# A change to a kernel

A Trainium2 kernel in raw Bass. Each change is traced through the code before it is run; then its result is given, and at the end why.

## The inputs

From the reference program:

~~~python
D_MODEL = 1024
BATCH = 1
SEQ = 512
DEPTH = 1
FOX_HEADS = 4
FOX_HEAD_DIM = D_MODEL // 16
RET_HEADS = 4
RET_HEAD_DIM = D_MODEL // 16
GDN_HEADS = 4
GDN_HEAD_DIM = D_MODEL // 8
FOX_WIDTH = FOX_HEADS * FOX_HEAD_DIM
RET_WIDTH = RET_HEADS * RET_HEAD_DIM
GDN_WIDTH = GDN_HEADS * GDN_HEAD_DIM
D_MIX = FOX_WIDTH + RET_WIDTH + GDN_WIDTH
Q_BLOCK = 128
RET_CHUNK = 128
GDN_CHUNK = 64
CONV_WIDTH = 4
RET_ANGLE_BASE = 10000.0
N_GROUPS = 4
EXPERTS_PER_GROUP = 8
TOP_K_EXPERTS = 2
EXPERT_FF = D_MODEL // 4
NORM_EPS = 1e-6
IN_SPLITS = (FOX_WIDTH, FOX_WIDTH, FOX_WIDTH, FOX_HEADS,
             RET_WIDTH, RET_WIDTH, RET_WIDTH, RET_WIDTH,
             GDN_WIDTH, GDN_WIDTH, GDN_WIDTH, GDN_WIDTH, GDN_HEADS, GDN_HEADS)
D_IN = sum(IN_SPLITS)
kernel_name = "hybrid_fox_retnet_gdn_hmoe"
F32 = jnp.float32
~~~

The reference program's inputs, by name, type and shape:

~~~text
x: float32 [1, 512, 1024]
norm1_w: float32 [1, 1024]
w_in: float32 [1, 1024, 3852]
fox_forget_bias: float32 [1, 4]
gdn_conv_w: float32 [1, 4, 1536]
gdn_a_log: float32 [1, 4]
gdn_dt_bias: float32 [1, 4]
gdn_norm_w: float32 [1, 128]
w_out: float32 [1, 1024, 1024]
norm2_w: float32 [1, 1024]
router_group_w: float32 [1, 1024, 4]
router_group_b: float32 [1, 4]
router_expert_w: float32 [1, 1024, 32]
router_expert_b: float32 [1, 4, 8]
expert_w1: float32 [1, 4, 8, 1024, 256]
expert_w3: float32 [1, 4, 8, 1024, 256]
expert_w2: float32 [1, 4, 8, 256, 1024]
final_norm_w: float32 [1024]
~~~

## The kernel

This version passes the check below. Parts that the changes do not touch are left out, as marked.

~~~python
from contextlib import ExitStack
import math
import numpy as np
import concourse.bass as bass
from concourse import mybir
F32 = mybir.dt.float32
F32R = mybir.dt.float32r
BF16 = mybir.dt.bfloat16
I32 = mybir.dt.int32
U32 = mybir.dt.uint32
ACT = mybir.ActivationFunctionType
ALU = mybir.AluOpType
AX_X = mybir.AxisListType.X
P = 128
D = 1024
S = 512
T = S // P
KC = D // P
# ... lines 19 to 22 left out
EPS = 1e-6
# ... lines 24 to 36 left out
GROUPS = [("n", "zb", GZ + 260, 260), ("n", "fv", FV, 260),
          ("t", "v0", GV, 256), ("t", "v1", GV + 256, 256), ("t", "k0", GK, 256), ("t", "k1", GK + 256, 256),
          ("t", "q0", GQ, 256), ("t", "q1", GQ + 256, 256),
# ... lines 40 to 44 left out
OUTB = [(0, 512), (512, 256), (768, 256)]
# ... lines 46 to 69 left out
    AFTER[18 + _i].append(("lv", 0, _i))
AFTER[23] += [("dec", 2), ("dec", 3), ("decx", 2)]
AFTER[24] += [("fin", 0), ("prep", 2), ("prep", 3)]
AFTER[25].append(("xt", 1))
for _i in range(LEVELS - 1):
    AFTER[25 + _i].append(("lv", 1, _i))
AFTER[26].append(("silu",))
AFTER[29] += [("lv", 1, LEVELS - 1), ("fin", 1)]
FOX = [(u // T, u % T) for u in range(NH // 2 * T)]
NFOX = len(FOX)
KSTEPS = NFOX + 2
WS = {1: 1, 3: 2, 5: 3}
OO = {0: 0, 2: 1, 4: 2, 6: 3}
RS = {0: (0, 0), 1: (0, 2), 3: (2, 0), 4: (2, 2)}
RO = {2: 0, 5: 1}
RT = {3: 0, 6: 1}
MT = [4, 5, 6, 7, 2, 3]
# ... lines 87 to 93 stand in the diff
            a += [("y", g // 2, n) for n in range(T if kind == "n" else 2)]
        for task in AFTER[g]:
            if task[0] == "vt":
                b.append(task)
            elif task[0] == "gcum":
                b.append(task)
            elif task[0] in ("ss", "ssT"):
                b.append(task)
            elif task[0] == "kt":
                b.append(task)
            elif task[0] == "prep":
                b += [(n, task[1]) for n in ("bB", "KK", "QK")]
            elif task[0] == "xt":
                b += [("XT", 2 * task[1]), ("XT", 2 * task[1] + 1)]
            elif task[0] == "lv":
                _, pr, lv = task
                b += [("Y", 2 * pr, lv), ("Y", 2 * pr + 1, lv)]
# ... lines 111 to 143 left out
BANK = {}
for _base, _order in ((0, ORDER_A), (4, ORDER_B)):
    _uses, _at, _held = [0] * 4, 0, None
    for _name in _order:
# ... lines 148 to 150 left out
        BANK[_name] = (_base + _b, _uses[_b])
# ... lines 152 to 155 left out
CONST = {}
_at = 0
for _name, _n in [("ident", P), ("eps", 1), ("eps128", 1), ("ones", P), ("iota", CAP), ("tok1", T), ("thr", 8),
# ... lines 159 to 162 left out
NCONST = _at
NSTAY = CONST["tri"][0]
def constant_table():
# ... lines 166 to 202 left out
    put("eps", np.full((P, 1), EPS))
    put("eps128", np.full((P, 1), EPS * P))
    return c
def build(nc, consts, x, n1w, w_in, foxb, convw, alog, dtb, gnw, w_out, n2w, rgw, rgb, rew, reb,
          ew1, ew3, ew2, fnw, out):
    KB = 1024
# ... lines 209 to 212 left out
    RM = R2 + 29 * KB
    R7 = RM + 16 * KB
    R8 = R7 + 12 * KB
    R9 = R8 + 12 * KB
    R5 = R9 + 20 * KB
    R4 = R5 + 8 * KB
    R3 = R4 + 20 * KB
    with ExitStack() as ctx:
        def at(name, shape, offset, dt=F32):
            return nc.alloc_sbuf_tensor_at(name, shape, dt, offset=BASE + offset)
        def sem(name):
            return ctx.enter_context(nc.semaphore(name))
        arena = ctx.enter_context(nc.sbuf_tensor("arena", [P, (229344 - BASE) // 4 - 16], F32))
        CT = at("CT", [P, NCONST], C0)
        def const(name, *dims):
            a, n = CONST[name]
            v = CT[:, a:a + n]
            return v if not dims else v.rearrange(dims[0], **dims[1])
        tri, ident, strict = const("tri"), const("ident"), const("strict")
        maskb = const("negmask").bitcast(BF16)
        ones, eps = const("ones"), const("eps")
        nM = const("nM", "p (l n) -> p l n", dict(l=LEVELS - 1))
        id64 = const("id64")
        dm = const("dm", "p (h n) -> p h n", dict(h=NH))
        cosT = const("cos", "p (t n) -> p t n", dict(t=T))
        sinT = const("sin", "p (t n) -> p t n", dict(t=T))
# ... lines 239 to 245 stand in the diff
        PGN = at("PGN", [P, P], q0 + 480)
        assert q0 + 480 + 512 <= R1
        hHi = at("hHi", [P, KC, S], R1, F32R)
        hLo = at("hLo", [P, KC, S], R1 + 16 * KB, F32R)
        gsz = HK * WMAX * 4
        late = (GR - 1) % 3, (GR - 1) % 2
        raw = [at(f"raw{i}", [P, HK, WMAX], R2 + (0 if i == late[0] else 3 + (i - late[0]) % 3) * gsz) for i in range(3)]
        whi = [at(f"whi{i}", [P, HK, WMAX], R2 + (1 if i == late[1] else 3) * gsz, F32R) for i in range(2)]
        wlo = [at(f"wlo{i}", [P, HK, WMAX], R2 + (2 if i == late[1] else 6) * gsz, F32R) for i in range(2)]
        assert 3 * gsz <= 16 * KB
        assert 7 * gsz <= 29 * KB
        X0 = at("X0", [P, T, D], RM)
        mix = at("mix", [P, T, D], RM)
        rq = at("rq", [P, T, 256], R7)
        rk = at("rk", [P, T, 256], R7 + 4 * KB)
        rv = at("rv", [P, T, 256], R7 + 8 * KB)
        oret = at("oret", [P, T, 256], R7)
        osq = at("osq", [P, T, 256], R7 + 4 * KB)
        fqT = at("fqT", [P, 2, S], R8)
# ... lines 265 to 271 stand in the diff
        cacc = [at(f"cacc{i}", [P, S], R9 + (8 + 2 * i) * KB) for i in range(2)]
        vS = [at(f"vS{i}", [P, S], R9 + (12 + 2 * i) * KB) for i in range(2)]
        nrm = [at(f"nrm{i}", [P, S], (R4 if i < 4 else R5) + 2 * (i % 4) * KB) for i in range(8)]
        sst = nrm[0]
        rtmp = [at(f"rtmp{i}", [P, T, NH, 32], R9 + (8 + 2 * i) * KB) for i in range(4)]
        FX = [R9 + (8 + 2 * i) * KB for i in range(6)] + [R1 + (20 + 2 * i) * KB for i in range(6)]
        Sx = [[at(f"Sx{i}{j}", [P, S], FX[j + 2 * i]) for j in range(2)] for i in range(2)]
        Pf = [[at(f"Pf{i}{j}", [P, S], FX[6 + j + 2 * i]) for j in range(2)] for i in range(2)]
        PT = [[at(f"PT{i}{j}", [P, T, P], FX[(4 if i == 0 else 10) + j]) for j in range(2)] for i in range(2)]
        small = at("small", [P, 1024], R9 + 16 * KB)
        attnT = at("attnT", [P, T, NH, P], R5)
        def pair(name, slot):
            return [at(f"{name}{i}", [P, NH, P], R4 + (slot * 2 + i) * 2 * KB) for i in range(2)]
        Nm, Xm, Um, Ym, Dm = (pair(n, i) for i, n in enumerate(("Nm", "Xm", "Um", "Ym", "Dm")))
        two = lambda a: a.rearrange("p (a b) n -> p a b n", a=2)
        gb01 = at("gb01", [P, 2, 2, 2, P], R9 + 12 * KB)
        gB = [gb01[:, 0], gb01[:, 1]] + [mix[:, 2 * i:2 * i + 2, 0:256].rearrange("p a (b n) -> p a b n", b=2) for i in range(2)]
        def compact(a, n):
# ... lines 290 to 302 left out
        gsq = [at(f"gsq{t}", [P, NH, P], R3 + (8 + 2 * t) * KB) for t in range(T)]
        sm0 = -(-(R2 + 7 * gsz) // 32) * 32
        keep = at("keep", [P, 136], sm0)
        assert sm0 + 544 <= RM
        ssx, rx = keep[:, 0:4], keep[:, 4:8]
        egl = keep[:, 8:24]
        mx, nmx, rs, ri = keep[:, 24:40], keep[:, 40:56], keep[:, 56:72], keep[:, 72:88]
        ssn, rn, ssx4 = keep[:, 88:104], keep[:, 104:120], keep[:, 120:136]
        def sml(a, n):
            return small[:, a:a + n]
        GAB = sml(0, 32).rearrange("p (t n) -> p t n", t=T)
        FFT = sml(32, 16).rearrange("p (t n) -> p t n", t=T)
        z8 = sml(48, 32).rearrange("p (t n) -> p t n", t=T)
        az, e8, dd, sv, qv, hv = (sml(80 + 32 * i, 32).rearrange("p (t n) -> p t n", t=T) for i in range(6))
        eb, beta, gg, ea = sml(272, 16), sml(288, 16), sml(304, 16), sml(320, 4)
        cum = sml(336, 48)
        _, egc, tl, etl, bgc, sp8 = sml(384, 16), sml(400, 16), sml(416, 16), sml(432, 16), sml(448, 16), sml(464, 32)
# ... lines 320 to 325 stand in the diff
        free = [sem(f"free{i}") for i in range(8)]
        s_const = sem("s_const"); s_const2 = sem("s_const2"); s_n1 = sem("s_n1"); s_cw = sem("s_cw"); s_par = sem("s_par")
        s_x = [sem(f"s_x{t}") for t in range(T)]
        raw_full = [sem(f"raw_full{i}") for i in range(3)]
        whi_done = sem("whi_done"); wlo_done = sem("wlo_done"); half_used = sem("half_used")
        ssx_done = sem("ssx_done"); xn_done = sem("xn_done"); hhi_done = sem("hhi_done")
        act_self = sem("act_self"); dve_self = sem("dve_self"); pool_self = sem("pool_self")
        tap0_done = sem("tap0_done"); silu_done = sem("silu_done")
        z_in = sem("z_in"); gexp_in = sem("gexp_in"); gexp_done = sem("gexp_done"); gates_done = sem("gates_done")
        cum_done = sem("cum_done"); rows_done = sem("rows_done"); cexp_done = sem("cexp_done")
        vb_done = sem("vb_done"); s_bw = sem("s_bw"); s_cB = sem("s_cB"); s_gB = [sem(f"s_gB{t}") for t in range(T)]; xe_done = sem("xe_done")
        sq_done = sem("sq_done"); root_done = sem("root_done"); ss_read = sem("ss_read"); kt_done = sem("kt_done")
        d_raw = sem("d_raw"); d_exp = sem("d_exp"); ds_ready = sem("ds_ready")
        di_ready = sem("di_ready"); qg_ready = sem("qg_ready")
        uinit = sem("uinit")
        y_copied = sem("y_copied")
        rot_done = sem("rot_done")
# ... lines 343 to 346 left out
        def psum(name):
            return pb[BANK[name][0]]
# ... lines 349 to 358 left out
        def wait_full(e, name):
            b, n = BANK[name]
            e.wait_ge(full[b], n + 1)
        def wait_read(e, name):
            b, n = BANK[name]
            e.wait_ge(free[b], n + 1)
        def release(ins, name):
            return ins.then_inc(free[BANK[name][0]], 1)
        tcol = {"v0": 8, "v1": 10, "k0": 4, "k1": 6, "q0": 0, "q1": 2}
        CONVN = {"v0": 0, "v1": 2, "k0": 4, "k1": 6, "q0": 8, "q1": 10}
        x2 = at("x2", [P, T, D], R3)
# ... lines 370 to 376 left out
        fnb = at("fnb", [P, D], W3_AT[1])
# ... lines 378 to 382 left out
        w2 = [at(f"w2_{i}", [P, 2, 2 * D], W2_AT[i]) for i in range(3)]
        xT = at("xT", [P, KC, P], 161 * KB)
        xg = [at(f"xg{i}", [P, D], R3 + (16 + 4 * i) * KB) for i in range(3)]
        oy0 = C0 + -(-NSTAY * 4 // 32) * 32
        oy = [at(f"oy{i}", [P, D], oy0 + 4 * i * KB) for i in range(3)]
        assert oy0 + 12 * KB <= q0
# ... lines 389 to 404 left out
        yt = [at(f"yt{i}", [P, 2, D], W1_AT[2] + 8 * KB * i) for i in range(T)]
        jk = at("jk", [P, D], W1_AT[0])
        selT = at("selT", [P, S], W1_AT[0] + 4 * KB)
        zt = at("zt", [P, D], R3 + 32 * KB)
# ... lines 409 to 421 left out
        h2d = nc.dram_tensor("h2d", [S, D], F32, kind="Internal")
        yd = nc.dram_tensor("yd", [2 * S, D], F32, kind="Internal")
# ... lines 424 to 428 left out
        rf_done = sem("rf_done"); one_set = sem("one_set"); pass_done = sem("pass_done"); rw_ready = sem("rw_ready"); lg_used = sem("lg_used"); ssp_done = sem("ssp_done"); ssp_sum = sem("ssp_sum"); r2_done = sem("r2_done")
# ... lines 430 to 447 left out
        def passes(e, unit, start, stop=None):
            start(0)
            e.wait_ge(route_done, 1)
            n = e.value_load(npi[0:1, 0:1], min_val=1, max_val=S // CAP)
            with e.Fori(0, n) as p:
                for u in range(PAIRS):
                    unit(p, u)
                if stop is not None:
                    stop(p)
                e.sem_inc(pass_done, 1)
                with e.If(p + 1 < n):
                    start(p + 1)
            return n
        def col(a, q):
            return a[:, bass.ds(q, 1)] if not isinstance(q, int) else a[:, q:q + 1]
        block = ctx.enter_context(nc.Block())
        @block.sync
        def _(sp):
# ... lines 466 to 473 stand in the diff
                    sp.wait_ge(wlo_done, g - 2)
                _, _, _, chunks, c0, w, _ = GRANULES[g]
                src = w_in[0] if g < GR_IN else w_out[0]
                sp.dma_start(part(raw[g % 3], g),
                             src[chunks[0] * P:(chunks[-1] + 1) * P, c0:c0 + w].rearrange("(c p) n -> p c n", p=P)
                             ).then_inc(raw_full[g % 3], 16)
            granule(0)
            for t in range(2, T):
# ... lines 482 to 488 stand in the diff
                             (PRB[:, 0:NG], rgb[0:1, :].broadcast_to([P, NG])),
                             (PRB[:, NG:], reb.rearrange("a g e -> a (g e)").broadcast_to([P, NE])),
                             (PGN[:, :], gnw[0:1, :].broadcast_to([P, P]))):
                sp.dma_start(dst, src).then_inc(s_par, 16)
            def rows_out():
                sp.wait_ge(rows_done, 1)
                sp.dma_start(cbd.ap()[0], rowsF).then_inc(s_bw, 16)
                sp.dma_start(cbd.ap()[1], rowsG).then_inc(s_bw, 16)
            def keys_in():
                for h in range(NH):
                    sp.dma_start(cB8[:, h, :].rearrange("p (t n) -> p t n", t=T),
                                 cbd.ap()[0:1].rearrange("o (t h) p -> o h t p", h=NH)[:, h].broadcast_to([P, T, P])
                                 ).then_inc(s_cB, 16)
            def rows_in(t):
                sp.dma_start(gB[t], cbd.ap()[1:2, NH * t:NH * (t + 1), :].rearrange("o (a b) n -> o a b n", a=2).broadcast_to([P, 2, 2, P])
                             ).then_inc(s_gB[t], 16)
# ... lines 505 to 510 stand in the diff
                    sp.wait_ge(s_bw, 32)
                    for h in range(2, NH):
                        wait_full(sp, ("vt", h))
                if 13 <= g < 13 + T:
                    rows_in(g - 13)
                if g == 19:
                    keys_in()
                if 4 <= g < 12:
                    sp.dma_start(yd.ap().rearrange("(a p) d -> a p d", p=P)[g - 4], zt[:, :]).then_inc(s_zero, 16)
            sp.wait_ge(mixg_done, NH)
            for t in range(T):
                sp.dma_start(x2[:, t, :], x[0, t * P:(t + 1) * P, :]).then_inc(s_x2, 16)
            sp.dma_start(n2p[:, :], n2w[0].rearrange("(c p) -> p c", p=P),
                         allow_slow_non_contiguous=True).then_inc(s_rw, 16)
            sp.dma_start(rw[:, :, 0:NG], rgw[0].rearrange("(c p) g -> p c g", p=P)).then_inc(s_rw, 16)
            sp.dma_start(rw[:, :, NG:], rew[0].rearrange("(c p) g -> p c g", p=P)).then_inc(s_rw, 16)
            def load_w1(u):
                sp.dma_start(w1[u % 4][:, :, :], w1v[u]).then_inc(w1_full[u % 4], 16)
# ... lines 529 to 587 left out
            sp.dma_start(fnb[:, :], fnw.rearrange("(a d) -> a d", a=1).broadcast_to([P, D])).then_inc(s_fn, 16)
# ... lines 589 to 597 left out
        def _(pe):
            order = {0: list(ORDER_A), 1: list(ORDER_B)}
            def begin(name):
                b, n = BANK[name]
                assert order[b // 4].pop(0) == name, name
                if n:
                    pe.wait_ge(free[b], n)
                return pb[b]
            def end(ins, name):
                ins.then_inc(full[BANK[name][0]], 1)
            def granule(g, ready=None, between=None):
# ... lines 609 to 611 left out
                for b in range(T if kind == "n" else 2):
# ... lines 613 to 615 left out
                    ps = begin(name) if at == 0 else psum(name)
                    if g == 0:
                        wait_read(pe, ("xT", b, 0))
                        wait_read(pe, ("xT", b, 1))
# ... lines 620 to 633 left out
                    if at == parts - 1:
                        end(m, name)
# ... lines 636 to 639 left out
            def four(name, f):
                ps = begin(name)
# ... lines 642 to 644 left out
                end(m, name)
            def blocks(name, f, parts=(UP, DN)):
                ps = begin(name)
# ... lines 648 to 650 left out
                end(m, name)
            def mm(o, l, r):
                return pe.matmul(o, l, r, start=True, stop=True)
            def task(k):
# ... lines 655 to 658 left out
                elif k[0] == "gcum":
                    pe.wait_ge(gates_done, 1)
                    ps = begin(k)
                    mm(ps[:, 0:16], tri, gg)
                    mm(ps[:, 16:32], ones, gg)
                    pe.matmul(ps[:, 32:48], tri, lf, start=True, stop=False)
                    pe.matmul(ps[:, 32:48], ones, lfc, start=False, stop=True)
                    mm(ps[0:16, 64:192], gg, tri)
                    pe.matmul(ps[0:16, 192:320], lf, tri, start=True, stop=False)
                    end(pe.matmul(ps[0:16, 192:320], lfc, ones, start=False, stop=True), k)
                elif k[0] == "ss":
                    ps = begin(k)
                    for h in range(NH):
                        pe.wait_ge(sq_done, NH * k[1] + h + 1)
                        m = mm(ps[32 * h:32 * h + 32, :], ones[:, 0:32], nrm[NH * k[1] + h][:, :])
                    end(m, k)
# ... lines 675 to 680 left out
                elif k[0] == "prep":
# ... lines 682 to 684 left out
                    four(("bB", t), lambda h, o: mm(o, br[:, 4 * t + h:4 * t + h + 1].broadcast_to([P, P]), ident))
                    four(("KK", t), lambda h, o: mm(o, kT[:, h, tk], kT[:, h, tk]))
                    four(("QK", t), lambda h, o: mm(o, kT[:, h, tk], qT[:, h, tk]))
                elif k[0] == "xt":
                    for t in (2 * k[1], 2 * k[1] + 1):
                        pe.wait_ge(uinit, t + 1)
                        blocks(("XT", t), lambda h, r, o: mm(o, Uc[t % 2][r, h, :], id64[r, :]))
                elif k[0] == "lv":
                    _, pr, lv = k
                    for i in range(2):
                        t = 2 * pr + i
                        wait_read(pe, ("Xp", t, lv - 1) if lv else ("XT", t))
                        if lv < LEVELS - 1:
                            blocks(("Y", t, lv), lambda h, r, o: mm(o, Nm[i][r, h, r], Xc[i][r, h, :]))
                        else:
                            blocks(("Y", t, lv), lambda h, r, o: mm(o, Nm[i][UP, h, DN], Xc[i][UP, h, :]), (DN,))
                    if lv:
                        for i in range(2):
                            blocks(("UT", 2 * pr + i, lv), lambda h, r, o: mm(o, Xc[i][r, h, :], id64[r, :]))
                    for i in range(2):
                        t = 2 * pr + i
                        wait_read(pe, ("Y", t, lv))
                        if lv:
                            wait_read(pe, ("UT", t, lv))
                        if lv < LEVELS - 1:
                            blocks(("Xp", t, lv), lambda h, r, o: mm(o, Uc[i][r, h, :], Yc[i][r, h, :]))
                        else:
                            blocks(("Up", t, lv), lambda h, r, o: mm(o, Yc[i][DN, h, :], Um[i][DN, h, DN]), (UP,))
                elif k[0] == "fin":
                    for i in range(2):
                        t = 2 * k[1] + i
                        wait_read(pe, ("Up", t, LEVELS - 1))
                        pe.wait_ge(kt_done, NH)
                        four(("wT", t), lambda h, o: mm(o, kbg[:, t, h, :], Um[i][:, h, :]))
                        four(("u0", t), lambda h, o: mm(o, Um[i][:, h, :], vb[:, t, h, :]))
            zb = zt[:, :].bitcast(BF16)
            def warm(n):
# ... lines 722 to 741 stand in the diff
                    task(k)
            for i in range(4):
                src = rq if i < 2 else rk
                pe.wait_ge(rot_done, 1 if i < 2 else 2)
                four(("rT", i), lambda t, o: pe.transpose(o, src[:, t, (i % 2) * P:(i % 2 + 1) * P], ident))
            pe.wait_ge(y_copied, 6)
            for k in range(KSTEPS):
                if k < NFOX:
                    pr, t = FOX[k]
                    w = (t + 1) * P
                    two = [begin(("fS", k, i)) for i in range(2)]
                    for i in range(2):
                        hp = slice(i * HD, (i + 1) * HD)
                        pe.matmul(two[i][:, 0:w], fqT[hp, pr, t * P:(t + 1) * P], fkT[hp, pr, 0:w], start=True, stop=False)
                    for i in range(2):
                        end(pe.matmul(two[i][:, t * P:w], maskb[:, P:2 * P], maskb[:, 0:P], start=False, stop=True), ("fS", k, i))
                if k in WS:
                    n = WS[k]
                    wait_read(pe, ("Sp", n - 1))
                    four(("wS", n), lambda h, o: mm(o, kbg[:, n, h, :], St[:, h, :]))
                if k in OO:
                    n = OO[k]
                    name = ("o", n)
                    ps = begin(name)
# ... lines 766 to 773 left out
                    end(m, name)
                    if n < T - 1:
                        four(("Sp", n), lambda h, o: mm(o, ktail[:, n, h, :], vb[:, n, h, :]))
                if k in RS:
# ... lines 778 to 780 left out
                    for j in (j0, j0 + 1):
                        pair_banks = [begin(("rS", n + i, j)) for i in range(2)]
                        for i in range(2):
                            hp = slice(i * HD, (i + 1) * HD)
                            end(mm(pair_banks[i][:, 0:PW[j]], rkT[hp, n // 2, j * P:(j + 1) * P], rqT[hp, n // 2, j * P:S]),
                                ("rS", n + i, j))
                if k in RO:
                    pr = RO[k]
                    name = ("rO", pr)
                    ps = begin(name)
# ... lines 791 to 798 left out
                    end(m, name)
# ... lines 800 to 803 left out
                if 1 <= k <= NFOX:
                    pr, t = FOX[k - 1]
                    for i in range(2):
                        name = ("fT", k - 1, i)
                        pe.wait_ge(pf_ready, 2 * k - 1 + i)
                        ps = begin(name)
                        for j in range(t + 1):
                            m = pe.transpose(ps[:, j * P:(j + 1) * P], Pf[(k - 1) % 2][i][:, j * P:(j + 1) * P], ident)
                        end(m, name)
                if k >= 2:
# ... lines 814 to 817 left out
                    ps = begin(name)
# ... lines 819 to 823 left out
                    end(m, name)
# ... lines 825 to 845 left out
            def logits(n, i):
                c = out_chunks(n)[i]
                ps = begin(("lg",)) if c == 0 else psum(("lg",))
# ... lines 849 to 855 left out
            def turn_last(t):
                wait_read(pe, ("y", NIN + NOUT - 1, t))
                for i, c in enumerate((KC - 2, KC - 1)):
                    name = ("hT", c) if t < T - 1 else ("hTl",)
                    ps = begin(name) if t == 0 or (t == T - 1 and i == 0) else psum(name)
                    at = t * P if t < T - 1 else i * P
                    m = pe.transpose(ps[:, at:at + P], x2[:, t, c * P:(c + 1) * P], ident)
                    if t == T - 2 or (t == T - 1 and i == 1):
                        end(m, name)
            def last_logits():
# ... lines 866 to 872 left out
                end(m, ("lg",))
# ... lines 874 to 891 left out
            ps = begin(name)
            for t in range(T):
# ... lines 894 to 896 left out
                if t < T - 1:
                    pe.matmul(ps[:, (t + 1) * NE:T * NE], onesb[:, :],
                              Mb[:, t * NE:(t + 1) * NE].unsqueeze(1).broadcast_to([P, T - 1 - t, NE]),
# ... lines 900 to 903 left out
            end(m, name)
# ... lines 905 to 943 left out
            def unit(p, u):
# ... lines 945 to 950 left out
                for c in range(KC):
                    for e in range(2):
                        r = slice(e * CAP, (e + 1) * CAP)
                        m = pe.matmul(pb[3][r, 0:FF], xT[:, c, r], w1[u % 4][:, e, c * FF:(c + 1) * FF],
# ... lines 955 to 965 left out
                for c in range(KC):
                    for e in range(2):
                        r = slice(e * CAP, (e + 1) * CAP)
                        m = pe.matmul(pb[7][r, 0:FF], xT[:, c, r], w3[s][:, e, c * FF:(c + 1) * FF],
# ... lines 970 to 984 left out
                for n in range(2):
                    for c in range(2):
                        for e in range(2):
                            r = slice(e * CAP, (e + 1) * CAP)
                            m = pe.matmul(pb[5 + n][r, :], hidT[:, c, r],
                                          w2[s][:, e, c * D + n * 512:c * D + (n + 1) * 512],
# ... lines 991 to 1002 left out
                used = PART_DONE[g - 2]
                if isinstance(used, int):
                    e.wait_ge(half_used, used)
                else:
                    wait_full(e, used)
            e.activation(part(whi[g % 2], g), part(raw[g % 3], g), ACT.Copy).then_inc(whi_done, 1)
        @block.scalar
        def _(act):
            cnt = [0]
            def link(ins):
                cnt[0] += 1
                ins.then_inc(act_self, 1)
                act.wait_ge(act_self, cnt[0])
            act.dma_start(PW48[:, :], convw[0].rearrange("k (b p) -> (k b) p", p=P)).then_inc(s_cw, 16)
            act.wait_ge(one_set, 1)
            act.activation(rs[0:1, 0:1], rs[0:1, 0:1], ACT.Sqrt)
            def squares(t):
# ... lines 1020 to 1027 stand in the diff
                    wait_full(act, name)
# ... lines 1029 to 1034 stand in the diff
            weight_high(act, 0)
            high_part(0)
            squares(2)
            high_part(1)
            squares(3)
            high_part(2)
            weight_high(act, 1)
            high_part(3)
            def evac(n):
                kind, what, _, w = GROUPS[n]
                if kind == "n":
                    for t in range(T):
                        name = ("y", n, t)
                        wait_full(act, name)
                        ps = psum(name)
                        cp = lambda dst, src: act.activation(dst, src, ACT.Copy)
                        if what == "fv":
                            cp(fv[:, t, :], ps[:, 0:256])
                            i = cp(FFT[:, t, :], ps[:, 256:260])
                        elif what == "zb":
                            cp(mix[:, t, GW + 260:D], ps[:, 0:252])
# ... lines 1056 to 1063 left out
                    act.wait_ge(free[BANK[name][0]], BANK[name][1] + 1)
                    act.sem_inc(y_copied, 1) if what not in ("zb", "za", "rg") else act.sem_inc(z_in, 1)
                elif what in ("fq", "fk"):
# ... lines 1067 to 1070 left out
                    act.wait_ge(free[BANK[name][0]], BANK[name][1] + 1)
                    act.sem_inc(y_copied, 1)
                else:
                    for b in range(2):
# ... lines 1075 to 1080 left out
                        act.activation(cacc[i % 2][:, :], psum(name)[:, :], ACT.Copy,
                                       scale=PCW[:, 3, blk:blk + 1]).then_inc(tap0_done, 1)
# ... lines 1083 to 1098 left out
            def task(k):
                if k[0] == "evac":
                    evac(k[1])
                elif k[0] == "gates":
                    act.wait_ge(gexp_in, 1)
                    act.activation(e8, az, ACT.Exp, scale=-1.0)
                    act.activation(eb.rearrange("p (t n) -> p t n", t=T), GAB[:, :, 4:8], ACT.Exp, scale=-1.0)
                    act.activation(ea, PAL[:, :], ACT.Exp).then_inc(gexp_done, 1)
# ... lines 1107 to 1111 left out
                elif k[0] == "ssT" and k[1] == 1:
                    act.wait_ge(ss_read, 2)
                    act.activation(rks, ssk, ACT.Sqrt, bias=eps)
                    act.activation(rqs[:, :], ssq, ACT.Sqrt, scale=float(P), bias=const("eps128")).then_inc(root_done, 1)
# ... lines 1116 to 1126 left out
                elif k[0] == "silu":
                    act.wait_ge(z_in, 3)
                    act.activation(mix[:, :, 256:D], mix[:, :, 256:D], ACT.Silu).then_inc(silu2_done, 1)
                    act.activation(PDT[0:1, 0:1], eps[0:1, :], ACT.Exp)
# ... lines 1131 to 1139 left out
                elif k[0] == "fin":
                    for t in (2 * k[1], 2 * k[1] + 1):
                        for name, dst, sc in ((("wT", t), kbg, -1.0), (("u0", t), vb, 1.0)):
                            wait_full(act, name)
                            j = act.activation(dst[:, t, :, :], psum(name)[:, :].rearrange("p (h n) -> p h n", h=NH),
                                               ACT.Copy, scale=sc)
# ... lines 1146 to 1160 left out
            for k in range(KSTEPS):
                if k < NFOX:
                    pr, t = FOX[k]
                    w = (t + 1) * P
                    for i in range(2):
# ... lines 1166 to 1169 left out
                        act.activation(Pf[k % 2][i][:, 0:w], Sx[k % 2][i][:, 0:w], ACT.Exp, scale=HD ** -0.5,
                                       bias=nmx[:, u:u + 1], accum_out=rs[:, u:u + 1]).then_inc(pe_ready, 1)
# ... lines 1172 to 1201 left out
                if k == KSTEPS - 2:
                    act.activation(PDT[0:1, 0:1], eps[0:1, :], ACT.Sqrt)
            act.wait_ge(ssr_done, 2)
            act.activation(ssn, ssn, ACT.Sqrt, scale=1.0 / P, bias=eps).then_inc(rtr_done, 1)
            act.activation(ssx4, ssx4, ACT.Sqrt, scale=1.0 / HD, bias=eps).then_inc(rtr_done, 1)
# ... lines 1207 to 1213 left out
            def squares_and_columns(n):
# ... lines 1215 to 1223 left out
                if n == NOUT - 1:
                    act.sem_inc(ssp_done, 1)
# ... lines 1226 to 1237 left out
            act.activation(ss2, ss2, ACT.Sqrt, scale=1.0 / D, bias=eps).then_inc(ss2_done, 1)
# ... lines 1239 to 1242 left out
            act.activation(PDT[0:1, 0:1], eps[0:1, :], ACT.Silu)
            def turned(U):
                act.wait_ge(xt_full, U + 2)
                act.wait_ge(up_full, U + 1)
                for c in range(HK):
                    m = act.activation(xT[:, c, :], pb[1][:, c * P:(c + 1) * P], ACT.Copy, scale=n2p[:, c:c + 1])
                m.then_inc(xt_ready, 1)
            def unit(p, u):
# ... lines 1251 to 1254 left out
                act.activation(sa[:, :], pb[3][:, 0:FF], ACT.Silu, scale=slot[:, u, 0:1]).then_inc(sa_ready, 1)
# ... lines 1256 to 1263 left out
            act.activation(PDT[0:1, 0:1], eps[0:1, :], ACT.Sqrt)
            for t in range(T):
# ... lines 1266 to 1268 left out
                act.activation(ssf[:, t:t + 1], ssf[:, t:t + 1], ACT.Sqrt, scale=1.0 / D, bias=eps).then_inc(ssf_done, 1)
        @block.gpsimd
        def _(pool):
# ... lines 1272 to 1280 left out
            def bc(m):
                return m.unsqueeze(1).broadcast_to([P, NH, P])
# ... lines 1283 to 1307 left out
            def rotary(r, n):
# ... lines 1309 to 1311 left out
                co = cosT.unsqueeze(2).broadcast_to([P, T, NH, 32])
                si = sinT.unsqueeze(2).broadcast_to([P, T, NH, 32])
# ... lines 1314 to 1329 left out
            for t in range(T):
                m4 = mix[:, t, GW:D].rearrange("p (h n) -> p h n", h=NH)
# ... lines 1332 to 1339 left out
            for g in range(GR_IN, GR - 2):
                weight_low(g + 2)
                if g == GR_IN + 2:
                    pool.wait_ge(s_rw, 48)
                    pool.tensor_tensor(rw[:, :, :], rw[:, :, :], n2p[:, :].unsqueeze(2).broadcast_to([P, KC, NG + NE]),
# ... lines 1345 to 1348 left out
            def gather(U, s, ready=2):
                pool.wait_ge(idx_ready, U + ready)
                pool.sem_inc(pool_step, 1)
# ... lines 1352 to 1354 left out
            def scatter(U, s):
                pool.wait_ge(oyA, U + 2)
                pool.wait_ge(oyB, U + 2)
                pool.sem_inc(pool_step, 1)
# ... lines 1359 to 1369 left out
                    gather(1, 1, ready=1)
                    gather(0, 0, ready=3)
                else:
                    scatter(p * PAIRS - 1, 0)
                    for k in range(2):
                        gather(p * PAIRS + k, k)
                gather(p * PAIRS + 2, 2)
            n = passes(pool, unit, start)
            for t in (1, 3):
                pool.wait_ge(s_y[t], 16)
                pool.tensor_tensor(yt[t][:, 0, :], yt[t][:, 0, :], yt[t][:, 1, :], ALU.add).then_inc(yy_done, 1)
        @block.vector
        def _(dve):
            cnt = [0]
            def link(ins):
                cnt[0] += 1
                ins.then_inc(dve_self, 1)
# ... lines 1387 to 1405 stand in the diff
                    dve.wait_ge(hhi_done, 2 * t + i + 1)
                    tk = slice(t * P, (t + 1) * P)
                    cs = slice(4 * i, 4 * i + 4)
                    j = dve.tensor_tensor(hLo[:, cs, tk], psum(name)[:, :].rearrange("p (c n) -> p c n", n=P),
                                          hHi[:, cs, tk].bitcast(F32), ALU.subtract)
                    release(j, name)
            normalize(0)
            normalize(1)
            token_low(0)
# ... lines 1415 to 1420 stand in the diff
                kind, what, _, _ = GROUPS[n]
                if what not in CONVN:
                    return
                for b in range(2):
                    name = ("y", n, b)
                    i = CONVN[what] + b
                    blk = tcol[what] + b
                    dve.wait_ge(tap0_done, i + 1)
                    a = cacc[i % 2]
                    for s in (1, 2, 3):
                        j = dve.scalar_tensor_tensor(out=a[:, s:S], in0=psum(name)[:, 0:S - s],
                                                     scalar=PCW[:, 3 - s, blk:blk + 1], in1=a[:, s:S],
                                                     op0=ALU.mult, op1=ALU.add)
                        if s < 3:
                            link(j)
                    release(j, name)
            def gates():
# ... lines 1438 to 1443 stand in the diff
                link(dve.tensor_tensor(hv[:, :, 4:8], FFT, fbv, ALU.add))
                link(dve.tensor_scalar(z8[:, :, 4:8], hv[:, :, 4:8], -1.0, None, ALU.mult))
                dve.scalar_tensor_tensor(out=az, in0=z8, scalar=-1.0, in1=z8, op0=ALU.mult, op1=ALU.max).then_inc(gexp_in, 1)
                dve.wait_ge(gexp_done, 1)
                link(dve.tensor_scalar(dd, e8, 2.0, None, ALU.add))
                link(dve.reciprocal(sv, dd))
                link(dve.tensor_tensor(sv, sv, e8, ALU.mult))
                link(dve.tensor_tensor(qv, sv, sv, ALU.mult))
                link(dve.tensor_scalar(hv, qv, 1.0 / 17, None, ALU.mult))
                for c in (15, 13, 11, 9, 7, 5, 3):
                    link(dve.scalar_tensor_tensor(out=hv, in0=hv, scalar=1.0 / c, in1=qv, op0=ALU.add, op1=ALU.mult))
                link(dve.scalar_tensor_tensor(out=hv, in0=hv, scalar=1.0, in1=sv, op0=ALU.add, op1=ALU.mult))
                link(dve.tensor_scalar(sp8, z8, 0.0, None, ALU.max))
                link(dve.scalar_tensor_tensor(out=sp8, in0=hv, scalar=2.0, in1=sp8, op0=ALU.mult, op1=ALU.add))
                link(dve.tensor_scalar(eb, eb, 1.0, None, ALU.add))
                dve.reciprocal(beta, eb)
                t3 = lambda a: a.rearrange("p (t n) -> p t n", t=T)
                link(dve.tensor_tensor(t3(gg), sp8[:, :, 0:4], ea.unsqueeze(1).broadcast_to([P, T, 4]), ALU.mult))
# ... lines 1462 to 1467 left out
            def task(k):
# ... lines 1469 to 1472 left out
                elif k[0] == "gcum":
# ... lines 1474 to 1479 left out
                    dve.wait_ge(free[BANK[k][0]], BANK[k][1] + 1)
                    dve.sem_inc(cum_done, 1)
                    dve.wait_ge(cexp_done, 1)
                    link(dve.tensor_tensor(bgc, beta, egc, ALU.mult))
                elif k[0] == "vt":
# ... lines 1485 to 1487 left out
                    bv = beta.rearrange("p (t n) -> p t n", t=T)[:, :, h:h + 1].broadcast_to([P, T, P])
                    release(dve.tensor_tensor(vb[:, :, h, :], v4(k), bv, ALU.mult), k)
                    dve.wait_ge(free[BANK[k][0]], BANK[k][1] + 1)
                    dve.sem_inc(vb_done, 1)
# ... lines 1492 to 1496 left out
                elif k[0] == "ssT":
# ... lines 1498 to 1500 left out
                    dve.wait_ge(free[BANK[k][0]], BANK[k][1] + 1)
                    dve.sem_inc(ss_read, 1)
                    if k[1]:
# ... lines 1504 to 1509 left out
                        dve.sem_inc(rk_done, 1)
                elif k[0] == "ktv":
# ... lines 1512 to 1516 left out
                    f = lambda a: a.rearrange("p (t n) -> p t n", t=T)[:, :, h:h + 1].broadcast_to([P, T, P])
                    dve.tensor_tensor(kbg[:, :, h, :], v4(name), f(bgr), ALU.mult)
                    release(dve.tensor_tensor(ktail[:, :, h, :], v4(name), f(etr), ALU.mult), name)
                    dve.wait_ge(free[BANK[name][0]], BANK[name][1] + 1)
                    dve.sem_inc(kt_done, 1)
# ... lines 1522 to 1528 left out
                elif k[0] == "prep":
# ... lines 1530 to 1538 left out
                    b, n = BANK[("KK", t)]
                    dve.wait_ge(free[b], n + 1)
# ... lines 1541 to 1549 left out
                    b, n = BANK[("bB", t)]
                    dve.wait_ge(free[b], n + 1)
                    half = lambda m, r: m[r, :].unsqueeze(1).broadcast_to([HB, NH, HB])
                    dve.tensor_tensor(Yc[i][UP, :, :], Nm[i][UP, :, UP], half(const("nM1"), UP), ALU.mult)
                    link(dve.tensor_tensor(Yc[i][DN, :, :], Nm[i][DN, :, DN], half(const("nM1"), DN), ALU.mult))
                    dve.tensor_tensor(Uc[i], Yc[i], id64.unsqueeze(1).broadcast_to([P, NH, HB]), ALU.add).then_inc(uinit, 1)
                elif k[0] == "lv":
                    _, pr, lv = k
                    if lv < LEVELS - 1:
                        mask = nM[:, lv, :].unsqueeze(1).broadcast_to([P, NH, HB])
# ... lines 1560 to 1576 left out
            for k in range(KSTEPS):
                if k < NFOX:
                    pr, t = FOX[k]
                    w = (t + 1) * P
                    for i in range(2):
# ... lines 1582 to 1589 left out
                        j = dve.tensor_tensor_reduce(out=Sx[k % 2][i][:, 0:w], in0=psum(name)[:, 0:w], in1=cB8[:, 2 * pr + i, 0:w],
                                                     scale=1.0, scalar=-3.0e38, op0=ALU.add, op1=ALU.max,
                                                     accum_out=mx[:, u:u + 1])
                        release(j, name)
                        dve.wait_ge(free[BANK[name][0]], BANK[name][1] + 1)
# ... lines 1595 to 1628 left out
                if k < NFOX:
                    pr, t = FOX[k]
                    w = (t + 1) * P
                    for i in range(2):
                        u = 2 * k + i
                        dve.wait_ge(pe_ready, u + 1)
                        link(dve.reciprocal(ri[:, u:u + 1], rs[:, u:u + 1]))
# ... lines 1636 to 1677 left out
            dve.sem_inc(slots_freed, 1)
# ... lines 1679 to 1686 left out
            for n in range(NOUT):
                for t in range(T):
                    name = ("y", NIN + n, t)
                    wait_full(dve, name)
                    xs = x2[:, t, OUTB[n][0]:sum(OUTB[n])]
                    release(dve.tensor_tensor(xs, psum(name)[:, 0:OUTB[n][1]], xs, ALU.add), name)
            wait_read(dve, ("y", NIN + NOUT - 1, T - 1))
            dve.sem_inc(slots_freed, 2)
# ... lines 1695 to 1711 left out
            def top(src, desc, mx_, one, scratch, n):
                b = lambda a: a.unsqueeze(2).broadcast_to([P, T, n])
                link(dve.tensor_reduce(mx_, src, AX_X, ALU.max))
                link(dve.tensor_tensor(scratch, src, b(mx_), ALU.is_equal))
                link(dve.tensor_tensor(scratch, scratch, desc.unsqueeze(1).broadcast_to([P, T, n]), ALU.mult))
# ... lines 1717 to 1720 left out
            dve.tensor_tensor(gd, gl, gm.unsqueeze(2).broadcast_to([P, T, NG]), ALU.subtract).then_inc(rexp_in, 1)
            link(dve.tensor_scalar(pen, goh, -1.0, -NEG, ALU.add, ALU.mult))
            link(dve.tensor_tensor(ml.rearrange("p t (g e) -> p t g e", g=NG), el.rearrange("p t (g e) -> p t g e", g=NG),
                                   pen.unsqueeze(3).broadcast_to([P, T, NG, EG]), ALU.add))
# ... lines 1725 to 1734 left out
            def token_columns():
                dve.tensor_copy(TG[:, :, :, 1], r2.unsqueeze(2).broadcast_to([P, T, PAIRS]))
                b1 = const("tok1").unsqueeze(2).broadcast_to([P, T, NE])
# ... lines 1738 to 1755 left out
            def gate_columns():
                h1, h2 = (a.rearrange("p t (a u) -> p t a u", a=2) for a in (oh1, oh2))
                g0, g1 = (g.unsqueeze(2).broadcast_to([P, T, PAIRS]) for g in (gate0, gate1))
# ... lines 1759 to 1764 left out
            def one_hots(U, q, rows=sel):
# ... lines 1766 to 1769 left out
                it = const("iota").unsqueeze(1).broadcast_to([P, 2 * T, CAP]).rearrange("p (t e) n -> p t e n", t=T)
                dve.tensor_tensor(rows[:, :, :, :], it, ev.broadcast_to([P, T, 2, CAP]), ALU.is_equal).then_inc(sel_ready, 1)
# ... lines 1772 to 1781 left out
            def turned(U):
                dve.wait_ge(xt_full, U + 2)
                dve.wait_ge(up_full, U + 1)
                dve.tensor_tensor(xT[:, 4:8, :], pb[2][:, :].rearrange("p (c n) -> p c n", n=P),
                                  n2p[:, 4:8].unsqueeze(2).broadcast_to([P, HK, P]), ALU.mult).then_inc(xt_ready, 1)
# ... lines 1787 to 1863 left out
_OUTS = [((1, S, D), "float32")]
# ... lines 1865 to 1886 left out
~~~

## The check

Each version is built for the chip and then run in the instruction-level simulator with its race detector on. The run must end, and the outputs must be finite and agree with the reference within bounds. A version can fail by a data race, a semaphore race, a deadlock, NaN or inf, wrong values, a read of memory that it has not written, or a refusal by the build. The simulator fills memory that was never written with NaN and refuses most reads of bytes that still belong to an earlier tile.

## Change 1, to the kernel above

~~~diff
--- before.py
+++ after.py
@@ -87,7 +87,7 @@
 PW = [S - j * P for j in range(T)]
 POFF = [sum(PW[:j]) for j in range(T)]
 def tensor_orders():
-    a, b = [("par",)], [("xT", t, i) for t in range(T) for i in range(2)]
+    a, b = [("nb", 0), ("nb", 1), ("par",)], [("xT", t, i) for t in range(T) for i in range(2)]
     for g in range(GR_IN):
         if g % 2 == 0:
             kind = GROUPS[g // 2][0]
@@ -239,7 +239,8 @@
         q0 = 17 * KB - 992
         assert NCONST * 4 <= q0 - 64
         PDT = at("PDT", [P, 4], q0 + 32)
-        PAL = at("PAL", [P, 4], q0 + 64)
+        PAE = at("PAE", [P, 8], q0 + 64)
+        PAL, epsm = PAE[:, 0:4], PAE[:, 4:5]
         PFB = at("PFB", [P, 4], q0 + 96)
         PRB = at("PRB", [P, NG + NE], q0 + 128)
         PCW = at("PCW", [P, 4, 12], q0 + 288)
@@ -265,7 +266,7 @@
         fkT = at("fkT", [P, 2, S], R8 + 4 * KB)
         fv = at("fv", [P, T, 256], R8 + 8 * KB)
         cB8 = at("cB8", [P, NH, S], R9)
-        n1b = at("n1b", [P, D], R9 + 12 * KB)
+        n1r = at("n1r", [1, D], R9 + 12 * KB)
         PW48 = at("PW48", [4 * 12, P], R9)
         rqs = at("rqs", [P, 16], q0 - 64)
         junk = at("junk", [P, D], R9 + 8 * KB)
@@ -320,6 +321,7 @@
         sp8 = sp8.rearrange("p (t n) -> p t n", t=T)
         lf, lfc = sml(496, 16), sml(608, 16)
         rowsG, rowsF = small[0:16, 640:768], small[0:16, 768:896]
+        onesr = small[0:1, 640:768]
         ssk, ssq, rks, br, bgr, etr = (sml(512 + 16 * i, 16) for i in range(6))
         pb = [ctx.enter_context(nc.psum_tensor(f"bank{i}", [P, 512], F32)) for i in range(8)]
         full = [sem(f"full{i}") for i in range(8)]
@@ -466,8 +468,8 @@
             def tokens(t):
                 sp.dma_start(X0[:, t, :], x[0, t * P:(t + 1) * P, :]).then_inc(s_x[t], 16)
             tokens(0)
+            sp.dma_start(n1r[:, :], n1w[0:1, :]).then_inc(s_n1, 16)
             sp.dma_start(CT[:, 0:NSTAY], consts[:, 0:NSTAY]).then_inc(s_const, 16)
-            sp.dma_start(n1b[:, :], n1w[0:1, :].broadcast_to([P, D])).then_inc(s_n1, 16)
             tokens(1)
             def granule(g):
                 if g >= 3:
@@ -482,7 +484,6 @@
                 tokens(t)
             for g in (1, 2):
                 granule(g)
-            sp.dma_start(CT[:, NSTAY:], consts[:, NSTAY:]).then_inc(s_const2, 16)
             for dst, src in ((PDT[:, :], dtb[0:1, :].broadcast_to([P, 4])),
                              (PAL[:, :], alog[0:1, :].broadcast_to([P, 4])),
                              (PFB[:, :], foxb[0:1, :].broadcast_to([P, 4])),
@@ -505,6 +506,8 @@
             sp.wait_ge(zero_set, 2)
             for g in range(3, GR_IN + 4):
                 granule(g)
+                if g == 3:
+                    sp.dma_start(CT[:, NSTAY:], consts[:, NSTAY:]).then_inc(s_const2, 16)
                 if g == 11:
                     rows_out()
                 if g == 13:
@@ -722,20 +725,24 @@
                 for _ in range(n):
                     pe.matmul(pb[3][:, 0:256], zb[:, 0:P], zb[:, 0:256], start=True, stop=True)
             pe.wait_ge(zero_set, 1)
-            warm(26)
+            warm(14)
+            pe.wait_ge(one_set, 1)
+            pe.wait_ge(s_n1, 16)
+            for i in range(2):
+                end(mm(begin(("nb", i))[:, :], onesr, n1r[:, i * 512:(i + 1) * 512]), ("nb", i))
             pe.wait_ge(s_const, 16)
             pe.wait_ge(s_cw, 16)
             name = ("par",)
             end(pe.transpose(begin(name)[:, 0:48], PW48[:, :], ident[0:48, 0:48]), name)
-            warm(12)
+            warm(6)
             def turn_tokens(t):
-                pe.wait_ge(xn_done, t + 1)
                 for i in range(2):
+                    pe.wait_ge(xn_done, 2 * t + i + 1)
                     four(("xT", t, i), lambda c, o: pe.transpose(o, X0[:, t, (4 * i + c) * P:(4 * i + c + 1) * P], ident))
             turn_tokens(0)
-            warm(16)
+            warm(10)
             turn_tokens(1)
-            warm(10)
+            warm(8)
             for g in range(GR_IN):
                 granule(g, between=lambda b: turn_tokens(b + 2) if g == 0 and b + 2 < T else None)
                 for k in AFTER[g]:
@@ -1020,8 +1027,8 @@
                 act.wait_ge(s_x[t], 16)
                 link(act.activation(junk[:, :], X0[:, t, :], ACT.Square, accum_out=ssx[:, t:t + 1]))
                 if t == 0:
-                    act.wait_ge(s_const, 16)
-                act.activation(ssx[:, t:t + 1], ssx[:, t:t + 1], ACT.Sqrt, scale=1.0 / D, bias=eps).then_inc(ssx_done, 1)
+                    act.wait_ge(one_set, 1)
+                act.activation(ssx[:, t:t + 1], ssx[:, t:t + 1], ACT.Sqrt, scale=1.0 / D, bias=epsm[:, :]).then_inc(ssx_done, 1)
             def high_part(t):
                 for i in range(2):
                     name = ("xT", t, i)
@@ -1029,6 +1036,7 @@
                     act.activation(hHi[:, 4 * i:4 * i + 4, t * P:(t + 1) * P],
                                    psum(name)[:, :].rearrange("p (c n) -> p c n", n=P), ACT.Copy).then_inc(hhi_done, 1)
             squares(0)
+            act.wait_ge(s_const, 16)
             wait_full(act, ("par",))
             release(act.activation(PCW[:, :, :].rearrange("p k b -> p (k b)"), pb[BANK[("par",)][0]][:, 0:48], ACT.Copy), ("par",))
             squares(1)
@@ -1387,19 +1395,24 @@
                 dve.wait_ge(dve_self, cnt[0])
             def v4(name):
                 return psum(name)[:, :].rearrange("p (h n) -> p h n", h=NH)
-            dve.memset(rs[0:1, 0:1], 1.0).then_inc(one_set, 1)
             dve.memset(zt[:, 0:P], 0.0).then_inc(zero_set, 1)
+            dve.memset(rs[0:1, 0:1], 1.0)
+            dve.memset(epsm[:, :], EPS)
+            dve.memset(onesr, 1.0).then_inc(one_set, 1)
             dve.memset(zt[:, P:], 0.0).then_inc(zero_set, 1)
             for i in range(2):
                 dve.memset(Um[i][DN, :, UP], 0.0)
             for one_ahead in (idx_full, idx_ready, xt_full, xt_ready, xt_ready, gate_full, sa_ready, up_full, hid_ready, ht_full, ht_ready, oyA, oyB):
                 dve.sem_inc(one_ahead, 1)
-            dve.wait_ge(s_n1, 16)
             def normalize(t):
                 dve.wait_ge(ssx_done, t + 1)
                 link(dve.reciprocal(rx[:, t:t + 1], ssx[:, t:t + 1]))
-                dve.scalar_tensor_tensor(out=X0[:, t, :], in0=X0[:, t, :], scalar=rx[:, t:t + 1], in1=n1b[:, :],
-                                         op0=ALU.mult, op1=ALU.mult).then_inc(xn_done, 1)
+                for i in range(2):
+                    if t == 0:
+                        wait_full(dve, ("nb", i))
+                    xs = X0[:, t, i * 512:(i + 1) * 512]
+                    dve.scalar_tensor_tensor(out=xs, in0=xs, scalar=rx[:, t:t + 1], in1=psum(("nb", i))[:, :],
+                                             op0=ALU.mult, op1=ALU.mult).then_inc(xn_done, 1)
             def token_low(t):
                 for i in range(2):
                     name = ("xT", t, i)
@@ -1415,6 +1428,9 @@
             normalize(2)
             token_low(1)
             normalize(3)
+            dve.wait_ge(xn_done, 2 * T)
+            for i in range(2):
+                dve.sem_inc(free[BANK[("nb", i)][0]], 1)
             token_low(2)
             token_low(3)
             def evac(n):
@@ -1438,6 +1454,7 @@
                 dve.wait_ge(y_copied, 1)
                 dve.wait_ge(z_in, 1)
                 dve.wait_ge(s_par, 16 * 6)
+                dve.wait_ge(s_const2, 16)
                 dtv = PDT[:, :].unsqueeze(1).broadcast_to([P, T, 4])
                 fbv = PFB[:, :].unsqueeze(1).broadcast_to([P, T, 4])
                 dve.tensor_tensor(z8[:, :, 0:4], GAB[:, :, 0:4], dtv, ALU.add)
~~~

### Trace

1. The hunks, in order.
 - `tensor_orders`: order A gains `("nb", 0), ("nb", 1)` ahead of `("par",)`.
 - `PAE` [P,8] at q0+64 replaces `PAL` [P,4]; `epsm` is its column 4.
 - `n1b` [P,D] becomes `n1r` [1,D] at R9+12 KB.
 - `onesr` is a view of `small[0:1, 640:768]`.
 - SP: the `s_n1` load moves ahead of `s_const` and loses its broadcast. The `s_const2` load moves into the granule loop after g == 3.
 - PE: warm counts change, two K=1 matmuls fill the nb banks, and `xn_done` is waited per half.
 - ACT: the bias becomes `epsm`, and the `s_const` wait moves after `squares(0)`.
 - DVE: memsets are reordered, `normalize` works in halves from PSUM, banks are freed by `sem_inc`, and `gates` gains a wait on `s_const2`.

2. Space. `PAE` takes 32 bytes, q0+64 to q0+96, and `PFB` starts at q0+96, so they touch without overlap. The PAL load fills columns 0 to 3 (bytes 0 to 15) and `epsm` is bytes 16 to 19. The DMA page mentions read-modify-write under 512 B only as a rate matter, and the two byte ranges are disjoint. `n1r` uses 4 KB on partition 0 of the old `n1b` range, above `junk` (R9+8 to R9+12 KB). Nothing grows past its neighbour.

3. Who writes each new operand before its first read?
 - `onesr`: `dve.memset(onesr, 1.0).then_inc(one_set, 1)`; PE has `pe.wait_ge(one_set, 1)`.
 - `n1r`: the SP load adds 16 to `s_n1`; PE has `pe.wait_ge(s_n1, 16)`.
 - `epsm`: a memset just before the one that increments. ACT waits `one_set` at its start and again in `squares(0)`. Does that increment cover the two earlier memsets, `rs` and `epsm`? VectorE is a strict FIFO in the Trainium skill's PSUM page, and the increment is on the last of the three engine instructions. The reader is another engine behind a semaphore, not the next VectorE op, so the same-engine stale-read warning is not this case.

4. Legality of the matmul: `mm(begin(("nb", i))[:, :], onesr, n1r[:, i*512:(i+1)*512])`. lhsT is [1,128] and rhs [1,512], both on partition 0; out is [128,512] fp32, exactly one 2 KiB bank. The product broadcasts the weight row to 128 partitions, with start set. On the DVE side, `scalar_tensor_tensor` has in0 in SBUF, in1 in PSUM and a scalar pointer in SBUF: one PSUM tensor input, which the PSUM page allows.

5. Banks of order A. Part of the allocator is left out; read as a rotation over four banks, nb0 → 0, nb1 → 1, par → 2, y(0,0) → 3, y(0,1) → 0, y(0,2) → 1, y(0,3) → 2. `warm` writes `pb[3][:, 0:256]`. Can it destroy something live? The last printed warm precedes `granule(0)`, so y(0,0) begins later on the same queue; nb and par are elsewhere. Meanwhile DVE reads banks 0 and 1, ACT reads bank 2, PE writes 3 and 4 to 7. Bank 3, which `warm` writes, is not shared at that point.

6. Counts: nb0 has n = 0, so `wait_full` asks full[0] >= 1, given by `end`. y(0,1) has n = 1 and `begin` waits free[0] >= 1. The only first increment is DVE's `dve.sem_inc(free[BANK[("nb", i)][0]], 1)`. It follows `dve.wait_ge(xn_done, 2 * T)`, that is 8, and `xn_done` gets two per token, 2·4 = 8, each on a completing read of the nb bank. So the sequencer-side increment cannot run ahead of the reads. Later increments of free[0] belong to y(0,1), which needs this one first, so no other increment can meet the wait.

7. Deadlock question: y(0,1) on bank 0 now waits for `normalize(3)`. Is that reachable without y(0,1)?
 - PE does `turn_tokens(0)`, `turn_tokens(1)`, then granule 0 with b = 0 on bank 3, which needs xT(0,*) released by `token_low(0)`.
 - `between(0)` runs `turn_tokens(2)`. Its exact place sits in lines left out; it is called per b, and b = 1 could come first.
 - DVE: normalize 0, 1, `token_low(0)`, normalize 2, `token_low(1)`, normalize 3, free.
 - ACT: squares 0, par, squares 1, `weight_high(0)`, `high_part(0)`, squares 2, `high_part(1)`, squares 3.
 `normalize(3)` thus needs squares 3, behind `high_part(1)`, which needs only xT(1,*) from before granule 0. `token_low(1)` needs hhi_done 3 and 4, also from `high_part(1)`. Whichever place `between` has, nothing before the free needs tokens 2 or 3 turned. No cycle.

8. `turn_tokens`, `xn_done` per half: t=0,i=0 waits 1, i=1 waits 2; t=1 waits 3 and 4; t=3 waits 7 and 8. Half i transposes columns (4i+c)·128, which are i·512 to i·512+511, the range `xs` that the matching increment covers. For i=0 the other half may still be in work on DVE, on disjoint columns. The reciprocal feeding `rx` is linked, so both halves read a settled scalar. `squares(t)` reads X0 before `ssx_done`, so the in-place write comes after.

9. Reuse of the nb operands. R9+12 KB is later `vS0`, `rtmp` and `gb01`; `small[0:16, 640:768]` is later `rowsG`. The visible chains to those writers go through y groups or gcum results, which PE produces after the nb matmuls in queue order. The exact writers of vS and rowsG are in lines left out.

10. The removed wait: `dve.wait_ge(s_n1, 16)` guarded `n1b`, which is gone; the replacement is `wait_full(dve, ("nb", i))` at t = 0, and later tokens follow in the same queue. ACT's dropped `s_const` wait in squares guarded `eps`, now `epsm`; it still waits before par and everything after. The `par` transpose uses `ident`, behind PE's own `s_const` wait.

11. The late `s_const2` load holds `CT[:, NSTAY:]`, from `tri` on. SP issues it after granule 3, whose printed wait is on `wlo_done` g−2 = 1. First printed consumer: gcum, `mm(ps[:, 0:16], tri, gg)`, behind `gates_done`, which follows the new `dve.wait_ge(s_const2, 16)` in `gates`. DVE's later mask uses come after that wait in its queue, and PE's prep, xt and level work comes after gcum. Pool's rotary reads cos and sin; its guard is in lines left out, as is whether Pool waits for this load ahead of its first low part, which would hold granule 3. No printed line does so.

12. DVE start order: `zero_set` now comes first, and covers zt[:, 0:P], 256 bf16 columns, exactly what `warm` reads. ACT's `one_set` wait is met three memsets later. Nothing there waits on ACT or PE.

13. Weighing: each printed hazard has its line. The riskiest new access is PE overwriting banks 0 and 1 with y(0,1) and y(0,2) after DVE's reads; `dve.wait_ge(xn_done, 2 * T)` before the two `sem_inc` calls closes it. What remains is unseen: hard-coded expert banks under a rotation shifted by two, and Pool's `s_const2` wait. The forecast is a pass; a hang or a race would be the likeliest miss.

Verdict before the run: it passes the check (chance of passing: 80 in 100).

### Result

The version passed the check. It also gave the right result on a Trainium2 chip.

## Why change 1 passed

A near version was refused by the build:

~~~text
AssertionError: SBUF tensor epsm_52 offset=33008 not aligned to 32
  line 1901, in kernel: build(nc, *args)
  line 243, in build: epsm = at("epsm", [P, 1], q0 + 80)
  line 222, in at: return nc.alloc_sbuf_tensor_at(name, shape, dt, offset=BASE + offset)
~~~

From that version to this one:

~~~diff
--- before.py
+++ after.py
@@ -240,6 +240,6 @@
         assert NCONST * 4 <= q0 - 64
         PDT = at("PDT", [P, 4], q0 + 32)
-        PAL = at("PAL", [P, 4], q0 + 64)
-        epsm = at("epsm", [P, 1], q0 + 80)
+        PAE = at("PAE", [P, 8], q0 + 64)
+        PAL, epsm = PAE[:, 0:4], PAE[:, 4:5]
         PFB = at("PFB", [P, 4], q0 + 96)
         PRB = at("PRB", [P, NG + NE], q0 + 128)
~~~

The rule comes from the build message: `alloc_sbuf_tensor_at` asserts that an SBUF tensor's offset is a multiple of 32. The skill's SBUF page asks only for element alignment of an operand, so this is the builder's stricter check on named tensors.

The near version declares `epsm = at("epsm", [P, 1], q0 + 80)`. With q0 = 17·1024 − 992 = 16416, that is 16496; the message's 33008 then gives BASE = 16512. Since 33008 = 32·1031 + 16, the build refuses it. This version allocates `PAE` at q0 + 64, which is 32992 = 32·1031, and takes `epsm` as `PAE[:, 4:5]`, a view that needs no allocation of its own. Its bytes are still q0 + 80 to q0 + 83. `PAE` ends at q0 + 96, where `PFB` begins.

The riskiest new ordering is the reuse of the two weight-row banks. `dve.wait_ge(xn_done, 2 * T)` waits for all eight half-token multiplies before the two `sem_inc` calls free the banks. No run shows what happens without that wait (not run). The passing run agrees with the orders traced for `onesr`, `n1r` and `epsm`, each behind `one_set` or `s_n1`.

The trace in hindsight. The forecast was right. Step 6 decided it: xn_done reaches 2·4 = 8, each increment on a completed read of a row bank, before those banks are freed; step 7 found no cycle through that wait. Step 2 computed the bytes of `PAE` and `PFB` correctly but tested overlap only, so it did not reach the offset check that the near version fails. Step 5's bank numbers rested on a guessed rotation, step 9 on unseen writers of `vS` and `rowsG`, step 11 on Pool's unseen guard. The pass settles the doubts of step 13 for the checker: neither the expert banks nor Pool's wait produced a hang or a race there. The right result on the chip agrees, without proving every ordering.

To carry over. When a change packs a new small SBUF tensor between existing ones at a fixed offset, check the builder's 32-byte offset alignment as well as overlap; a view inside an aligned tensor is not allocated separately.
